# A change to a kernel

A Trainium2 kernel in raw Bass. Each change is traced through the code before it is run; then its result is given, and at the end why.

## The inputs

From the reference program:

~~~python
D_MODEL = 2048
BATCH = 1
SEQ = 512
DEPTH = 1
CTX_LEN = 256
GRID_W = 64
D_MIX = D_MODEL
D_GDN = D_MIX // 2
D_RWKV = D_MIX - D_GDN
GDN_HEAD = 128
GDN_HEADS = D_GDN // GDN_HEAD
RWKV_HEAD = 64
RWKV_HEADS = D_RWKV // RWKV_HEAD
CONV_K = 5
CHUNK = 64
LORA_W = 96
LORA_A = 96
EPS = 1e-6
GN_EPS = 64e-5
GDN_COLS = 4 * D_GDN + 4 * GDN_HEADS
RWKV_SHIFT_COLS = 3 * D_RWKV + 2 * LORA_W + 2 * LORA_A
RWKV_COLS = RWKV_SHIFT_COLS + D_RWKV
IN_COLS = GDN_COLS + RWKV_COLS
_first_inputs = first_inputs
_narrow_inputs = first_inputs
D_MIX_2 = D_MODEL
HEAD_DIM = 64
D_ATTN = D_MIX_2 // 2
D_CONV = D_MIX_2 - D_ATTN
N_Q_HEADS = D_ATTN // HEAD_DIM
N_KV_HEADS = 4
GQA_GROUP = N_Q_HEADS // N_KV_HEADS
D_KV = N_KV_HEADS * HEAD_DIM
WINDOW = 128
BLOCK = 128
CONV_WIDTH = 31
CONV_GROUPS = D_CONV // HEAD_DIM
N_BUCKETS = 32
MAX_DISTANCE = 128
LN_EPS = 1e-5
ALPHA = (2.0 * DEPTH) ** 0.25
BETA = (8.0 * DEPTH) ** -0.25
D_IN = sum(SPLIT_SIZES)
_first_inputs_2 = second_inputs
def setup_inputs(seed=0):
    out = dict(first_inputs(seed))
    for name, value in second_inputs(seed + 1).items():
        if name != "x":
            out[name + "_2"] = value
    return out
def setup_inputs(seed=0):
    import zlib
    import numpy as np
    out = dict(_drawn_inputs(seed))
    spreads = {}
    factors = {'sinks_2': 2.88, 'conv_b_2': 8.0}
    for name, (base, spread) in spreads.items():
        noise = np.random.default_rng([zlib.crc32(name.encode()), seed]).standard_normal(out[name].shape)
        drawn = base * np.exp(spread * noise) if base else spread * noise
        out[name] = jnp.asarray(drawn.astype(out[name].dtype))
    for name, factor in factors.items():
        out[name] = (out[name] * factor).astype(out[name].dtype)
    return out
~~~

## The kernel

This version passes the check below. Parts that the changes do not touch are left out, as marked.

~~~python
import math
from contextlib import ExitStack
import concourse.bass as bass
from concourse import mybir
F32 = mybir.dt.float32
F32R = mybir.dt.float32r
ALU = mybir.AluOpType
ACT = mybir.ActivationFunctionType
AX_X = mybir.AxisListType.X
P = 128
D = 2048
KT = D // P
LAT, CTX = 512, 256
TOK = LAT + CTX
GH = 8
PAIRS = 8
# ... lines 17 to 20 left out
UN = 6
# ... lines 22 to 37 left out
def program(nc, io, out):
    ctx = ExitStack()
    with ctx:
        def sb(name, shape, dtype=F32, scope=ctx):
            return scope.enter_context(nc.sbuf_tensor(name, shape, dtype))
        def pb(name, shape):
            return ctx.enter_context(nc.psum_tensor(name, shape, F32))
        def sem(name):
            return ctx.enter_context(nc.semaphore(name))
# ... lines 47 to 57 left out
        first, work = ctx.enter_context(ExitStack()), ctx.enter_context(ExitStack())
        hT = mixers.enter_context(nc.sbuf_tensor("hT", [P, KT, TOK], F32, side="right"))
        ring = sb("ring", [P, RING, HK, P], scope=first)
        arena = sb("arena", [P, io["arena"]], scope=first)
# ... lines 62 to 83 left out
        ydram = nc.dram_tensor("ydram", [16, P, LAT], F32, kind="Internal").ap()
# ... lines 85 to 87 left out
        at = [0]
        def carve(*shape):
            n = 1
            for s in shape:
                n *= s
            v = env["arena"][:, at[0]:at[0] + n]
            at[0] += n
            assert at[0] <= env["arena"].shape[1], at[0]
            if len(shape) == 1:
                return v
            names = "abcd"[:len(shape)]
            return v.rearrange("p (" + " ".join(names) + ") -> p " + " ".join(names),
                               **{k: s for k, s in zip(names[1:], shape[1:])})
        S = {}
# ... lines 102 to 108 left out
        rk_d = nc.dram_tensor("rk_d", [PAIRS, 2, 3, P, 2, UN, 64], F32, kind="Internal").ap()
        rx_d = nc.dram_tensor("rx_d", [PAIRS, 2, P, 2, UN, 64], F32, kind="Internal").ap()
        rv_d = nc.dram_tensor("rv_d", [PAIRS, 2, P, 2, UN, 64], F32, kind="Internal").ap()
        re_d = nc.dram_tensor("re_d", [PAIRS, 2, P, 2, UN], F32, kind="Internal").ap()
        rb_d = nc.dram_tensor("rb_d", [PAIRS, P, LAT], F32, kind="Internal").ap()
        rz_d = nc.dram_tensor("rz_d", [PAIRS, P, LAT], F32, kind="Internal").ap()
# ... lines 115 to 122 left out
                env["arena"] = sb("arena_b", [P, GATES], scope=gates_work)
# ... lines 124 to 129 left out
                env["arena"] = sb("arena_p", [P, WORK], scope=halves_of_h)
            if prefixes == "rg":
                halves_of_h.close()
                env["arena"] = sb("arena_r", [P, CORE], scope=work)
# ... lines 134 to 140 left out
                env["arena"] = sb("arena2", [P, io["arena"] - KT * LAT - 4 * HK * P])
# ... lines 142 to 148 left out
    io, hT, par, cst, gate, mod2, carve, pr = (e[k] for k in ("io", "hT", "par", "cst", "gate", "mod2", "carve", "pr"))
    S, pj, xu, tp8, ones, ident, rows = (e[k] for k in ("S", "pj", "xu", "tp8", "ones", "ident", "rows"))
# ... lines 151 to 285 left out
def phase_gates(nc, e):
    io, hT, carve, S, pj, rows = (e[k] for k in ("io", "hT", "carve", "S", "pj", "rows"))
# ... lines 288 to 307 left out
    with nc.Block() as block:
# ... lines 309 to 356 left out
        def _(dve):
# ... lines 358 to 383 left out
            for d in range(2):
                first = 15 if d else 0
# ... lines 386 to 428 left out
def delta_core(nc, e, free):
    io, S, xu, tp, pjl, pjc, ident, ones, lmask, incl, pr = (
        e[k] for k in ("io", "S", "xu", "tp", "pjl", "pjc", "ident", "ones", "lmask", "incl", "pr"))
# ... lines 432 to 437 left out
        at, view = [0], free[name]
        def carve(*shape):
            n = 1
            for s in shape:
                n *= s
            at[0] += n
            assert at[0] <= view.shape[1], (name, at[0], view.shape[1])
            return shaped(view[:, at[0] - n:at[0]], *shape) if len(shape) > 1 else view[:, at[0] - n:at[0]]
        return carve
    soon, carve, last = carver("soon"), carver("then"), carver("last")
    A = soon(3 * TOK + LAT)
    k_a, KB, q_a = A[:, 0:TOK], shaped(A[:, TOK:3 * TOK], 2, TOK), A[:, 3 * TOK:3 * TOK + LAT]
    G = shaped(free["G"], 2, TOK)
    ET = shaped(free["ET"], 2, UN, P)
# ... lines 452 to 455 left out
    T = carve(2, UN, P)
# ... lines 457 to 459 left out
    KL = [carve(2, UN, P) for _ in range(2)]
# ... lines 461 to 473 left out
    NT, NX = 8, 6
    def size(l):
        return 8 << l
    def delta_sync(sp):
        def load_a(a):
            if a:
                sp.wait_ge(S["g_mt"], a)
                sp.wait_ge(S["g_d"], a)
            sp.dma_start(A, ga_d[a]).then_inc(S["g_la"], 16)
            for d in range(2):
                sp.dma_start(G[:, d, 0:LAT], gate_rows[0, d, a, 0:LAT].partition_broadcast(P)).then_inc(S["g_lg"], 16)
                sp.dma_start(G[:, d, LAT:TOK], gate_rows[0, d, a, GC:GT].partition_broadcast(P)).then_inc(S["g_lg"], 16)
# ... lines 486 to 697 left out
    def delta_vector(dve):
# ... lines 699 to 703 left out
        def start(a, n):
# ... lines 705 to 717 left out
            elif n == 1:
                dve.wait_ge(S["g_e"], 2 * a + 2)
                for d in range(2):
                    dve.wait_ge(S["g_lt"], 2 * a + d + 1)
                    dve.tensor_tensor(LT[a % 2][:, d], tp[:, d], ET[:, d], ALU.mult).then_inc(S["g_ltc"], 1)
            elif n == 2:
# ... lines 724 to 727 left out
                for d in range(2):
                    dve.tensor_tensor(MT[a % 3][:, d], tp[:, 0, 0:4], ET[:, d, 0:4], ALU.mult).then_inc(S["g_mtc"], 1)
# ... lines 730 to 738 left out
        def invert(b, n):
# ... lines 740 to 758 left out
            elif n in (G_VALUES, G_KEYS):
                w = n - G_VALUES
                dve.wait_ge(S["g_vk"], 2 * b + w + 1)
                for d in range(2):
                    dst, c = (KL[b % 2][:, d], tail[b % 3][:, d]) if w else (bV[b % 2][:, d], gc[:, b, 2 + d])
                    dve.tensor_tensor(dst, tp[:, w], c.unsqueeze(2).to_broadcast([P, UN, P]), ALU.mult).then_inc(S["g_vkc"], 1)
# ... lines 765 to 817 left out
        def rest(heads_out):
# ... lines 819 to 825 left out
            dve.wait_ge(S["r_st"], 1 + 16 * PAIRS)
# ... lines 827 to 837 left out
def stream(sp, e, src, half, tiles, start=0):
# ... lines 839 to 845 left out
def split_weights(pool, e, done, loaded, first, halves_n):
    S, ring, w_loaded, w_used = (e[k] for k in ("S", "ring", "w_loaded", "w_used"))
    hi, lo = e["parts"]
    one = e["ones"][:, 0:1].to_broadcast([P, HK * P])
    with pool.Fori(0, halves_n // RING) as i:
        for s in range(RING):
# ... lines 852 to 854 left out
            pool.wait_ge(S[done], DONE + first + i * RING + s - 1)
            pool.tensor_tensor(h, w, one, ALU.mult).then_inc(S[done + "h"], 1)
            pool.wait_ge(S[done + "h"], first + i * RING + s + 1)
            pool.tensor_tensor(l, w, h.bitcast(F32), ALU.subtract).then_inc(w_used, 1)
def column_tile(pe, e, done, lat, ready, each=None):
    S, high, low, w_used = (e[k] for k in ("S", "high", "low", "w_used"))
    w_high, w_low = e["parts"]
    for hf in range(2):
# ... lines 863 to 869 left out
            ah, al = high[:, kk], low[:, kk]
            pe.matmul(lat, wh[:, c], ah, start=kk == 0, stop=False)
            pe.matmul(lat, wh[:, c], al, start=False, stop=False)
            last = pe.matmul(lat, wl[:, c], ah, start=False, stop=kk == KT - 1)
# ... lines 874 to 885 stand in the diff
        eng.dma_start(e["lb_d"][:, g].rearrange("u (i j) -> i u j", j=16),
                      LT[s].rearrange("p d u t -> p (d u) t")[:, :, at:at + 16]).then_inc(S[q + "_h1"], 16)
def blocks_in(sp, e, S, q, a, LBr, LB):
    sp.wait_ge(S[q + "_h1"], 128 * a + 128)
    for d, dst in enumerate((LBr[0:48], LB[64:112])):
        sp.dma_start(dst, e["lb_d"][6 * d:6 * d + 6].rearrange("u g c -> (u g) c")).then_inc(S[q + "_h2"], 16)
# ... lines 892 to 906 left out
def begin_blocks(dve, S, q, a, ZB, first):
    if not first:
# ... lines 909 to 935 left out
def half_tile(pe, e, lat, ctxp, s, hf):
    high, low, wh, wl = (e[k] for k in ("high", "low", "wh", "wl"))
    for k in range(HK):
        kk = hf * HK + k
        for n, (w, a) in enumerate(((wh, high), (wh, low), (wl, high))):
            first, final = kk == 0 and n == 0, kk == KT - 1 and n == 2
# ... lines 942 to 945 left out
def split_high(act, e, n):
    S = e["S"]
    act.wait_ge(S[f"p_w{n % 2}"], n // 2 * 16 + 16)
    if n >= RING:
        act.wait_ge(S["p_done"], n - RING + 1)
    act.activation(e["wh"][:, n % RING], e["ring2"][:, n % 2], ACT.Copy).then_inc(S["p_hi"], 1)
def split_low(dve, e, n):
    S = e["S"]
    dve.wait_ge(S["p_hi"], n + 1)
    dve.tensor_tensor(e["wl"][:, n % RING], e["ring2"][:, n % 2], e["wh"][:, n % RING].bitcast(F32), ALU.subtract).then_inc(S["p_split"], 1)
# ... lines 956 to 969 left out
def phase_proj(nc, e):
    io, carve, S, pj, xu, tp8, blk, istk, rst, RP, pr = (
        e[k] for k in ("io", "carve", "S", "pj", "xu", "tp8", "blk", "istk", "rst", "RP", "pr"))
    C, cst, unused = (e[k] for k in ("C", "cst", "unused"))
    rk_d, rx_d, rv_d, re_d, rb_d, rz_d = (e[k] for k in ("rk_d", "rx_d", "rv_d", "re_d", "rb_d", "rz_d"))
# ... lines 975 to 1008 left out
    def streams_stored(engine):
        engine.wait_ge(S["p_out"], 1 + PAIRS * (OUT[0] + OUT[1]))
        engine.wait_ge(S["p_vs"], 1 + PAIRS * 80)
        engine.wait_ge(S["p_bz"], 1 + PAIRS * 16)
        engine.wait_ge(S["p_zs"], 1 + PAIRS * 16)
# ... lines 1014 to 1019 left out
    with nc.Block() as block:
# ... lines 1021 to 1025 left out
        def _(sp):
            def halves_of(t, n0, n1):
                for n in range(n0, n1):
                    src = io["w_lr"][bass.ds(t + n // 2, 1), :, n % 2 * HK:(n % 2 + 1) * HK].rearrange("a p k c -> p (a k) c")
                    if not isinstance(t, int) or t * 2 + n >= 2:
                        sp.wait_ge(S["p_split"], t * 2 + n - 1)
                    sp.dma_start(e["ring2"][:, n % 2], src).then_inc(S[f"p_w{n % 2}"], 16)
            def lora_up(i):
                for d in range(2):
                    src = io["w_lup"][bass.ds(i, 1), :, d * 2 * P:(d + 1) * 2 * P].rearrange("a p c -> p (a c)")
                    sp.dma_start(lw[d][0:LORA].rearrange("p b c -> p (b c)"), src).then_inc(S["p_lw"], 16)
            def store_streams(i, d):
                sp.wait_ge(S["p_x"], i * 2 + d + 1)
                for hh in range(2):
                    for c, n, s0 in r_segs(d, hh):
                        for q, src in enumerate((sg, bb, kd)):
                            sp.dma_start(rk_d[bass.ds(i, 1), hh, q, :, d, s0:s0 + n].rearrange("a p u t -> p (a u) t"),
                                         src[:, 64 * c:64 * (c + n)].rearrange("p (u t) -> p u t", t=64)).then_inc(S["p_out"], 16)
                        sp.dma_start(re_d[bass.ds(i, 1), hh, :, d, s0:s0 + n].rearrange("a p u -> p (a u)"),
                                     eg[:, c:c + n]).then_inc(S["p_out"], 16)
                    c, n, s0 = r_segs(d, hh)[0]
                    n = min(n, r_lat(hh))
                    sp.dma_start(rx_d[bass.ds(i, 1), hh, :, d, s0:s0 + n].rearrange("a p u t -> p (a u) t"),
                                 gi[:, 64 * c:64 * (c + n)].rearrange("p (u t) -> p u t", t=64)).then_inc(S["p_out"], 16)
            def store_values(i):
                sp.wait_ge(S["p_vc"], i * 2 + 2)
# ... lines 1052 to 1141 left out
                    half_tile(pe, e, lats[b][:, 0:LAT], ctxs[b][:, 0:CTX] if ctx else None, 2 * b + hf, hf).then_inc(S["p_done"], 1)
# ... lines 1143 to 1219 left out
        def _(act):
# ... lines 1221 to 1230 left out
            def scaled(h, j):
                src, dst = raws[j], mixed[j]
# ... lines 1233 to 1407 left out
        def _(dve):
# ... lines 1409 to 1433 left out
            def sums(i, d):
                back = slice(None, None, -1 if d else 1)
                dve.wait_ge(S["p_sg"], 1 + i * 4 + 2 * d + 2)
                for n0 in (0, 384):
                    link(dve.tensor_tensor_scan(cs[:, n0:n0 + 384][:, back], rst[d][:, back], sg[:, n0:n0 + 384][:, back], 0.0, ALU.mult, ALU.add))
                dve.tensor_tensor(sg, cs, sg, ALU.subtract).then_inc(S["p_cs"], 1)
            def streams(i, d):
                dve.wait_ge(S["p_ka"], i * 2 + d + 1)
# ... lines 1442 to 1445 left out
                else:
                    dve.wait_ge(S["p_zs"], 1 + i * 16 + 16)
                    link(dve.tensor_copy(kds, kd[:, 0:LAT]))
                dve.wait_ge(S["p_ex"], i * 2 + d + 1)
# ... lines 1450 to 1454 left out
                dve.tensor_tensor(gi[:, 0:LAT], r, gi[:, 0:LAT], ALU.mult).then_inc(S["p_x"], 1)
# ... lines 1456 to 1512 left out
            def period(i):
                m = 16 + 8 * i
                dve.wait_ge(S["p_rt"], i * 2 + 2)
# ... lines 1516 to 1521 left out
                if i == PAIRS - 1:
                    dve.wait_ge(S["p_lo"], 2 * PAIRS)
# ... lines 1524 to 1529 left out
                dve.wait_ge(S["p_x"], i * 2 + 2)
                dve.scalar_tensor_tensor(kds, r, prm(i, R_RK), kds, ALU.mult, ALU.mult).then_inc(S["p_rk"], 1)
# ... lines 1532 to 1536 left out
                dve.wait_ge(S["p_bs"], i + 1)
                dve.tensor_tensor(kds, v[:, 0:LAT], up[0][:, 0:LAT], ALU.mult).then_inc(S["p_bv"], 1)
                dve.wait_ge(S["p_bv"], 1 + i + 1)
# ... lines 1540 to 1548 left out
            dve.memset(eps[:], 1e-6).then_inc(S["p_v0"], 1)
            dve.memset(VX[:], 0.0).then_inc(S["p_v0"], 1)
# ... lines 1551 to 1563 left out
            for j in range(4):
                x = (raw_k, raw_v)[j % 2]
                weights(2 * j + 4)
                dve.wait_ge(S["p_ev"], j + 1)
                link(dve.tensor_scalar(lora[part, j], x[part], lc[part, j, 0:1], None, ALU.mult))
                shift(dve, lora[:, j], x, lc[:, j], 6, part)
                shift(dve, lora[:, j], x, lc[:, j], 4, part).then_inc(S["p_mix"], 1)
# ... lines 1571 to 1576 left out
            mixes(0, 1, "p_kr")
            weights(16)
            mixes(0, 2, "p_mv")
# ... lines 1580 to 1584 left out
            dve.wait_ge(S["p_mix"], 4)
            dve.wait_ge(S["p_split"], 2 * TILES)
OUT_DVE, OUT_ACT, OUT_AT = (0, 2, 4, 9), (0, 2, 4, 11), 7
def phase_rwkv(nc, e):
    io, carve, S, pj, xu, tp8, istk, RP = (
        e[k] for k in ("io", "carve", "S", "pj", "xu", "tp8", "istk", "RP"))
    rk_d, rx_d, rv_d, re_d, rb_d, rz_d, ydram, unused = (
# ... lines 1592 to 1601 stand in the diff
    RX, MB, MC = ([carve(2, NL[hh], 64) for hh in range(2)] for _ in range(3))
    eg = [carve(2, UN) for _ in range(2)]
    Xs = carve(2, UN, 32)
    e["at"][0] = max(e["at"][0], at_set + 19800)
# ... lines 1606 to 1620 left out
    arena = e["arena"]
    free = dict(Z=Z, LBr=LBr, LB=LB, ZBr=ZBr, ZB=ZB, tm=tm, bmask=bmask[:, 0:8], soon=soon, G=G, LT=delta_LT, ET=ET,
                then=arena[:, at_set:at_out], last=arena[:, at_out:at_kept])
    delta_sync, delta_tensor, delta_scalar, delta_vector = delta_core(nc, e, free)
    csk, acc = e["csk"], e["arena"][:, CORE - 16 * 512:].rearrange("p (g c) -> p g c", c=512)
# ... lines 1626 to 1630 left out
    HEADS = (slice(0, 64), slice(64, 128))
    MERGE = 3
    NT, NX = 2 * MERGE, 2 * MERGE - 2
# ... lines 1634 to 1638 left out
    def slot(hh, j, d):
        return r_slots(d, hh).index(chunk(hh, j, d))
    def lmask64(level, d):
        at = 12 + 2 * 2 * 64 + ((level - 4) * 2 + d) * 32
        return bmask[:, at:at + 32]
    def load_set(eng, a, there):
        i, hh = a // 2, a % 2
        eng.dma_start(RX[hh][:].rearrange("p d u t -> p d (u t)"), rx_d[i, hh, :, :, 0:NL[hh]].rearrange("p d u t -> p d (u t)")).then_inc(there, 16)
        eng.dma_start(KX[hh][:].rearrange("p d u t -> p (d u t)"), rk_d[i, hh, 0].rearrange("p d u t -> p (d u t)")).then_inc(there, 16)
        eng.dma_start(V[hh][:].rearrange("p d u t -> p (d u t)"), rv_d[i, hh].rearrange("p d u t -> p (d u t)")).then_inc(there, 16)
        eng.dma_start(eg[hh][:].rearrange("p d u -> p (d u)"), re_d[i, hh].rearrange("p d u -> p (d u)")).then_inc(there, 16)
    def set_there(eng, a):
        if a:
            eng.wait_ge(S["r_lp"], a * SET)
        else:
            eng.wait_ge(S["r_ls"], SET)
# ... lines 1655 to 1658 left out
    with nc.Block() as block:
        @block.gpsimd
        def _(pool):
            for n, name in enumerate(("r_y", "r_st")):
                pool.memset(unused[:, n:n + 1], 0.0).then_inc(S[name], 1)
            for x in range(256):
                if x >= LATE:
                    pool.wait_ge(S["r_lu"], x - LATE + 1)
                pool.dma_start(late[:, x % LATE], io["w_ada"][8 + x // 16, :, x % 16]).then_inc(S[f"r_lw{x % LATE}"], 16)
        @block.sync
# ... lines 1669 to 1675 stand in the diff
                sp.wait_ge(S["r_y"], 1 + i)
                sp.dma_start(bv[:], rb_d[i]).then_inc(S["r_lb"], 16)
                sp.dma_start(z[:], rz_d[i]).then_inc(S["r_lb"], 16)
            def blocks_there(a):
                sp.wait_ge(S["r_pa"], a * 2 + 2)
                blocks_out(sp, e, S, "r", a, LT[a % 2], range(4))
                blocks_in(sp, e, S, "r", a, LBr, LB)
            def blocks_back(a):
                inverse_out(sp, e, S, "r", a, ZBr, ZB)
# ... lines 1685 to 1698 stand in the diff
        @block.tensor
        def _(pe):
            delta_start, delta_rest = delta_tensor(pe)
            def done(last, sem):
                for ins in last:
# ... lines 1704 to 1713 stand in the diff
                if name == "BT":
# ... lines 1715 to 1732 stand in the diff
                                          start=True, stop=True) for hs in HEADS]
# ... lines 1734 to 1741 stand in the diff
                        last = [pe.matmul(o[hs, d, u], T[hs, d, u] if l else TT[a % 2][hs, d, u], istk[hs], start=True, stop=True)
                                for hs in HEADS]
# ... lines 1744 to 1753 stand in the diff
                        last = [pe.matmul(o[hs, d, u], LT[a % 2][hs, d, u], T[hs, d, u], start=True, stop=True) for hs in HEADS]
                    done(last, "r_x")
            def right(a, l):
                o = bank(a, f"right{l}")
                for d in range(2):
                    pe.wait_ge(S["r_xs"], a * NX + (l - 1) * 2 + d + 1)
                    for u in range(UN):
# ... lines 1761 to 1773 stand in the diff
                    right(a, R_RIGHT.index(n) + 1)
            def scan(i, hh, fill):
                m = i * 2 + hh
                O = outs[i % 2]
                for j in range(UN):
                    at = [(d, chunk(hh, j, d), slot(hh, j, d)) for d in range(2)]
                    if j == 0:
                        set_there(pe, m)
                        pe.wait_ge(S["r_tt"], m * NT + NT)
                    for d, c, u in at:
                        for hs in HEADS:
                            pe.matmul(W_[hs, d], LC[hh][hs, d, u], V[hh][hs, d, u], start=d == 0, stop=False, skip_group_check=True)
                    pe.wait_ge(S["r_s"], states_by(m, j))
                    for d, c, u in at:
                        last = [pe.matmul(W_[hs, d], KX[hh][hs, d, u], St[hs, d], start=False, stop=True, skip_group_check=True) for hs in HEADS]
                    done(last, "r_w")
                    for d, c, u in at:
                        for hs in HEADS:
                            pe.matmul(DS_[hs, d], CT[hh][hs, d, u], V[hh][hs, d, u], start=d == 0, stop=False, skip_group_check=True)
                    for d, c, u in at:
                        for hs in HEADS:
                            pe.matmul(DS_[hs, d], istk[hs], St[hs, d], start=False, stop=False, skip_group_check=True)
                    for d, c, u in at:
                        if c < 8:
                            begins = hh == 0 and j == 4 and d == 0
                            if begins and i >= 2:
                                pe.wait_ge(S["r_y"], i)
                            for hs in HEADS:
                                pe.matmul(O[hs, c], RX[hh][hs, d, u], St[hs, d], start=begins, stop=False, skip_group_check=True)
                            for hs in HEADS:
                                pe.matmul(O[hs, c], MC[hh][hs, d, u], V[hh][hs, d, u], start=False, stop=False, skip_group_check=True)
                    fill(3 * j)
                    pe.wait_ge(S["r_wc"], m * 6 + j + 1)
# ... lines 1807 to 1810 left out
                    pe.wait_ge(S["r_sac"], m * 6 + j + 1)
# ... lines 1812 to 1815 left out
                    for d, c, u in at:
                        if c < 8:
                            done([pe.matmul(O[hs, c], MB[hh][hs, d, u], SA[j % 2][hs, d], start=False, stop=True, skip_group_check=True)
                                  for hs in HEADS], "r_o")
                    fill(3 * j + 2)
            def heads_out(i):
                pe.wait_ge(S["r_yx"], i + 1)
                for c in range(8):
                    last = [pe.matmul(outs[i % 2][hs, c], Oc[hs, c], istk[hs], start=True, stop=True) for hs in HEADS]
                done(last, "r_yt")
            def pair(i, more, first=False):
                def fill0(n):
                    prepare(i * 2 + 1, n)
                    if n == OUT_AT and not first:
# ... lines 1830 to 1837 left out
            products(0)
# ... lines 1839 to 1841 left out
            for i in range(1, PAIRS - 1):
                pair(i, True)
            pair(PAIRS - 1, False)
            delta_rest(lambda: heads_out(PAIRS - 1))
# ... lines 1846 to 1868 stand in the diff
                    for d in range(2):
# ... lines 1870 to 1875 stand in the diff
                    act.wait_ge(S["r_w"], m * 12 + 2 * j + 2)
                    if j:
                        act.wait_ge(S["r_sa"], m * 12 + 2 * j)
                    act.activation(W[:], W_, ACT.Copy, scale=-1.0).then_inc(S["r_wc"], 1)
                    if j == 0 and m + 1 < 2 * PAIRS:
                        load_set(act, m + 1, S["r_lp"])
                    for n in range(3 * j, 3 * j + 3):
                        fill(n)
            def heads_out(i, n):
                if n == 0:
                    act.wait_ge(S["r_oc"], i + 1)
                    act.activation(osq[:].rearrange("p c t -> p (c t)"), Oc[:].rearrange("p c t -> p (c t)"), ACT.Square).then_inc(S["r_sq"], 1)
                elif n == 1:
                    act.wait_ge(S["r_vr"], i + 1)
                    act.activation(rstd[:], rstd[:], ACT.Sqrt, bias=eps[:], scale=1.0 / 64).then_inc(S["r_sd"], 1)
                elif n == 2:
                    act.wait_ge(S["r_lb"], i * 32 + 32)
                    act.activation(zs[:], z[:], ACT.Sigmoid).then_inc(S["r_zs"], 1)
                else:
                    act.wait_ge(S["r_y"], 1 + i + 1)
                    act.dma_start(ydram[i + 8], ybuf[:]).then_inc(S["r_st"], 16)
            def pair(i, more, first=False):
                def fill0(n):
                    if n in OUT_ACT and not first:
                        heads_out(i - 1, OUT_ACT.index(n))
# ... lines 1901 to 1917 left out
        def _(dve):
            delta_start, delta_rest = delta_vector(dve)
            n_ = [0]
            def link(ins):
                n_[0] += 1
                ins.then_inc(S["r_v"], 1)
                dve.wait_ge(S["r_v"], n_[0])
            dve.memset(eps[:], 64e-5).then_inc(S["r_v0"], 1)
            dve.memset(LB, 0.0).then_inc(S["r_v0"], 1)
            dve.wait_ge(S["r_v0"], 2)
            dve.wait_ge(S["r_b16"], 16)
            def group(a, name, n):
                hh, o = a % 2, bank(a, name)
                dve.wait_ge(S["r_q"], a * 6 + 2 * n + 2)
                dst, mask, nu = {"LC": (LC, strict64, UN), "MB": (MB, incl64, NL[hh]), "MC": (MC, incl64, NL[hh])}[name]
                dve.tensor_tensor(dst[hh][:], o[:, :, 0:nu], mask.unsqueeze(2).to_broadcast([P, 2, nu, 64]), ALU.mult).then_inc(S["r_pd"], 1)
            def spread(a):
                dve.wait_ge(S["r_h4"], 64 * a + 64)
                dve.tensor_tensor(TT[a % 2][:].rearrange("p d u (b j) -> p (d u) b j", j=16),
                                  Z[:].rearrange("p d u j -> p (d u) j").unsqueeze(2).to_broadcast([P, 2 * UN, 4, 16]),
                                  bmask[:, 8:12].unsqueeze(1).unsqueeze(3).to_broadcast([P, 2 * UN, 4, 16]), ALU.mult).then_inc(S["r_t"], 2)
            def blocks(a, n):
                if n == R_TURNED:
                    begin_blocks(dve, S, "r", a, ZB, a == 0)
                    blocks_turn(dve, S, "r", a, LBr, LB)
                for k in R_STEPS.get(n, ()):
                    step_blocks(dve, S, "r", a, k, LB, ZB, tm)
# ... lines 1945 to 1955 stand in the diff
                    for d in range(2):
                        dve.wait_ge(S["r_x"], a * 2 * NX + (l - 1) * 4 + 2 * d + 2)
                        mk = lmask64(l + 3, d).rearrange("p (n b) -> p n b", b=b).unsqueeze(1).to_broadcast([P, UN, 32 // b, b])
                        dve.tensor_tensor(Xs[:, d].rearrange("p u (n b) -> p u n b", b=b), halves(o[:, d], b, d), mk, ALU.mult).then_inc(S["r_xs"], 1)
                if n in R_RIGHT:
                    l = R_RIGHT.index(n) + 1
                    b, o = 8 << l, bank(a, f"right{l}")
                    for d in range(2):
                        dve.wait_ge(S["r_u"], a * 2 * NX + (l - 1) * 4 + 2 * d + 2)
                        v = halves(T[:, d], b, d)
                        dve.tensor_tensor(v, v, o[:, d, :, 0:32].rearrange("p u (n b) -> p u n b", b=b), ALU.add).then_inc(S["r_t"], 1)
            def later(m, n):
                which = 0 if m < 4 else 2
                at = sum(LATER.get(q, 0) for q in range(n))
                for k in range(at, at + LATER.get(n, 0)):
                    c, a = csk[:, 3 * k + which:3 * k + which + 1], acc[:, m]
                    dve.wait_ge(S[f"r_lw{k % LATE}"], m * (256 // LATE) + k // LATE * 16 + 16)
                    if k == 0:
                        dve.tensor_scalar(a, late[:, k % LATE], c, None, ALU.mult).then_inc(S["r_lu"], 1)
                    else:
                        dve.wait_ge(S["r_lu"], m * 16 + k)
                        dve.scalar_tensor_tensor(a, late[:, k % LATE], c, a, ALU.mult, ALU.add).then_inc(S["r_lu"], 1)
            def scan(i, hh, fill):
                m = i * 2 + hh
                egs = eg[hh][:].rearrange("p d u -> p (d u)")
                for j in range(UN):
# ... lines 1982 to 1986 left out
                    dve.wait_ge(S["r_sa"], m * 12 + 2 * j + 2)
                    dve.tensor_copy(SA[j % 2][:], SA_).then_inc(S["r_sac"], 1)
                    fill(3 * j + 1)
                    later(m, 3 * j + 1)
                    dve.wait_ge(S["r_ds"], m * 12 + 2 * j + 2)
                    dve.tensor_tensor(St[:], DS_, egs[:, u0:u1 + 1:u1 - u0].unsqueeze(2).to_broadcast([P, 2, 64]), ALU.mult).then_inc(S["r_s"], 1)
                    fill(3 * j + 2)
                    later(m, 3 * j + 2)
            def heads_out(i, n):
                O, yT = outs[i % 2], outs[i % 2].rearrange("p c t -> p (c t)")
                if n == 0:
                    dve.wait_ge(S["r_o"], outs_by(2 * i + 1))
# ... lines 1999 to 2001 left out
                    dve.tensor_tensor(Oc[:], O, mean.unsqueeze(2).to_broadcast([P, 8, 64]), ALU.subtract).then_inc(S["r_oc"], 1)
                elif n == 1:
                    dve.wait_ge(S["r_sq"], i + 1)
                    dve.tensor_reduce(rstd[:], osq[:], AX_X, ALU.add).then_inc(S["r_vr"], 1)
                elif n == 2:
                    dve.wait_ge(S["r_sd"], i + 1)
                    link(dve.reciprocal(rstd[:], rstd[:]))
                    dve.tensor_tensor(Oc[:], Oc[:], rstd.unsqueeze(2).to_broadcast([P, 8, 64]), ALU.mult).then_inc(S["r_yx"], 1)
                    dve.wait_ge(S["r_zs"], i + 1)
                    link(dve.tensor_tensor(z[:], z[:], zs[:], ALU.mult))
                else:
                    dve.wait_ge(S["r_yt"], 2 * i + 2)
                    link(dve.scalar_tensor_tensor(bv[:], yT, rp[:, R_GG:R_GG + 1], bv[:], ALU.mult, ALU.add))
                    dve.wait_ge(S["r_st"], 1 + i * 16)
                    dve.scalar_tensor_tensor(ybuf[:], bv[:], rp[:, R_GB:R_GB + 1], z[:], ALU.add, ALU.mult).then_inc(S["r_y"], 1)
            def pair(i, more, first=False):
# ... lines 2018 to 2026 stand in the diff
                def fill1(n):
                    if more:
                        prepare(i * 2 + 2, n)
                        blocks(i * 2 + 3, n)
                    else:
                        delta_start(0, n)
                if i:
                    dve.wait_ge(S["r_s"], i * 13)
                dve.memset(St[:], 0.0).then_inc(S["r_s"], 1)
                scan(i, 0, fill0)
                scan(i, 1, fill1)
            for n in range(18):
# ... lines 2039 to 2044 stand in the diff
            pair(PAIRS - 1, False)
            delta_rest(lambda n: heads_out(PAIRS - 1, n))
def phase_out(nc, e):
    io, carve, S, pj, gate, mod2, pr, ones = (e[k] for k in ("io", "carve", "S", "pj", "gate", "mod2", "pr", "ones"))
# ... lines 2049 to 2171 left out
def phase_two(nc, e):
    io, ring, carve, S, pj, xu, tp8, pr, ones, ident, mod2, out = (
        e[k] for k in ("io", "ring", "carve", "S", "pj", "xu", "tp8", "pr", "ones", "ident", "mod2", "out"))
# ... lines 2175 to 2218 left out
    with nc.Block() as block:
# ... lines 2220 to 2263 left out
        def _(pe):
# ... lines 2265 to 2270 left out
            for i in range(4):
# ... lines 2272 to 2277 left out
                def scores(h):
                    if h >= 2:
                        pe.wait_ge(S["n_at"], i * 2 + h // 2)
                    hs = slice(64 * (h % 2), 64 * (h % 2) + 64)
# ... lines 2282 to 2294 left out
                def values(h):
# ... lines 2296 to 2298 left out
                    hs = slice(64 * (h % 2), 64 * (h % 2) + 64)
# ... lines 2300 to 2379 left out
        def _(act):
# ... lines 2381 to 2404 left out
            for i in range(4):
# ... lines 2406 to 2426 left out
                T = 8 * i
# ... lines 2428 to 2513 left out
        def _(dve):
# ... lines 2515 to 2540 left out
            def unit(u):
# ... lines 2542 to 2659 left out
            norm_rows(KT, X, 8, 2)
PHASES = [(phase_mod, "a"), (phase_gates, "b"), (phase_proj, "pq"), (phase_rwkv, "rg"),
          (phase_out, "o"), (phase_two, "nz")]
SEMS = """a_par a_cst a_rows a_zero a_add a_x a_sig a_sq a_ss a_eps a_rt a_scl a_xn a_h a_hc a_cs a_mc a_d a_used a_row a_turn a_w0 a_w1 a_w2 a_w3 a_w4 a_w5 a_w6 a_w7
b_h b_l b_z b_w b_out b_scan b_x b_p b_tr b_ea b_y b_v b_gc b_ex b_eg
g_b16 g_d g_ds g_e g_la g_lc g_lg g_lt g_ltc g_lv g_m g_mt g_mtc g_o g_oo g_rt g_s g_sa g_sac g_sh g_md g_sq g_ss g_st g_t g_tr g_tt g_u g_v g_v0 g_vk g_vkc g_w g_wc g_x g_xs g_y g_z g_h1 g_h2 g_h3 g_h4 g_fl g_fb g_zm
q_conv q_nc q_nl q_ns q_pre q_ps q_rc q_rows q_rw q_sig q_silu q_sq q_ss q_st q_v0 q_vs q_zs q_zz q_tr
p_bs p_bv p_bz p_cs p_done p_ev p_ex p_hi p_ka p_kr p_lo p_lw p_mix p_mv p_out p_pre p_rk p_rt p_sg p_split p_sq p_ss p_th p_v p_v0 p_vc p_vs p_vt p_vx p_w0 p_w1 p_x p_zs r_b16 r_ds r_la r_lb r_ls r_lp r_m r_o r_oc r_p r_pa r_pe r_q r_s r_sa r_sac r_sd r_sq r_st r_t r_tr r_tt r_u r_v r_v0 r_vr r_w r_wc r_x r_xs r_y r_yt r_yx r_z r_zero r_zs r_lu r_lw0 r_lw1 r_lw2 r_lw3 r_h1 r_h2 r_h3 r_h4 r_fl r_fb r_zm r_pd
o_y0 o_y1 o_y2 o_y3 o_y4 o_y5 o_y6 o_y7 o_w o_x o_xx o_r o_ss o_sq o_v o_rt o_n o_h o_b o_bd o_bm o_done o_doneh o_yh o_yl o_hh o_hl
n_done n_doneh n_hi n_vt n_ysh n_ysl n_xa n_xs n_pw n_kv n_dup n_ev n_at n_sc n_p n_tr n_pt n_pv n_y n_ks n_cv n_m n_x n_u n_v0 n_v
z_g z_gm z_xs z_s z_sq z_ss z_u z_y z_r z_c z_rt z_n z_i z_m z_rr z_o z_st""".split()
def constants():
    import numpy as np
    cols, at, n = [], {}, 0
    def add(name, a):
        nonlocal n
        a = np.asarray(a, np.float32).reshape(P, -1)
        at[name] = n
# ... lines 2678 to 2825 left out
~~~

## The check

Each version is built for the chip and then run in the instruction-level simulator with its race detector on. The run must end, and the outputs must be finite and agree with the reference within bounds. A version can fail by a data race, a semaphore race, a deadlock, NaN or inf, wrong values, a read of memory that it has not written, or a refusal by the build. The simulator fills memory that was never written with NaN and refuses most reads of bytes that still belong to an earlier tile.

## Change 1, to the kernel above

~~~diff
--- before.py
+++ after.py
@@ -874,12 +874,12 @@
         last.then_inc(S[done], 1)
 STEPS = 15
 LATE = 4
-LATER = {0: 1, 1: 2, 5: 2, 6: 1, 7: 2, 8: 2, 9: 2, 10: 1, 11: 1, 17: 2}
-R_STEPS = {12: range(0, 3), 13: range(3, 6), 14: range(6, 9), 15: range(9, 12), 16: range(12, 15)}
-R_BT, R_CT, R_LC, R_MB, R_MC, R_SPREAD, R_NEXT, R_TURNED, R_DONE = 0, 2, 1, 3, 4, 4, 8, 12, 17
-R_TURN, R_LEFT, R_RIGHT = (5, 9, 12), (6, 10), (7, 11)
+LATER = {0: 1, 2: 1, 3: 1, 4: 2, 5: 1, 6: 1, 8: 1, 9: 1, 13: 2, 14: 2, 15: 1, 16: 1, 17: 1}
+R_STEPS = {5: range(0, 2), 6: range(2, 4), 7: range(4, 6), 8: range(6, 8), 9: range(8, 10), 11: range(10, 13), 12: range(13, 15)}
+R_SPREAD, R_BT, R_NEXT, R_LC, R_CT, R_MB, R_MC, R_TURNED, R_DONE = 0, 0, 1, 2, 4, 6, 9, 5, 12
+R_TURN, R_LEFT, R_RIGHT = (1, 7, 11), (3, 8), (5, 10)
 R_ORDER_OF = {name: n for n, name in enumerate(
-    ("BT", "LC", "CT", "MB", "MC", "turn0", "left1", "right1", "next", "turn1", "left2", "right2", "turn2"))}
+    ("BT", "turn0", "next", "LC", "left1", "CT", "right1", "MB", "turn1", "left2", "MC", "right2", "turn2"))}
 def blocks_out(eng, e, S, q, a, LT, of):
     for g in of:
         s, at = slice(16 * g, 16 * g + 16), 16 * g % LT.shape[3]
@@ -1592,10 +1592,10 @@
         e[k] for k in ("rk_d", "rx_d", "rv_d", "re_d", "rb_d", "rz_d", "ydram", "unused"))
     NL = [r_lat(0), r_lat(1)]
     unit = 2 * UN * P
-    soon, G, delta_LT = carve(3 * unit), carve(unit), carve(unit)
-    at_key = e["at"][0]
-    KA, BX, CX, T = (carve(2, UN, 64) for _ in range(4))
-    ET = e["arena"][:, at_key:at_key + unit]
+    KA, BX, CX = ([carve(2, UN, 64) for _ in range(2)] for _ in range(3))
+    soon = e["arena"][:, 0:3 * unit]
+    G, delta_LT, ET = carve(unit), carve(unit), carve(unit)
+    T = carve(2, UN, 64)
     LT = [carve(2, UN, 64) for _ in range(2)]
     at_set = e["at"][0]
     KX, V, BT, CT, LC, TT = ([carve(2, UN, 64) for _ in range(2)] for _ in range(6))
@@ -1669,7 +1669,7 @@
         def _(sp):
             def load_a(a, of=(0, 1, 2)):
                 for q in of:
-                    dst = (KA, BX, CX)[q]
+                    dst = (KA, BX, CX)[q][a % 2]
                     sp.dma_start(dst[:].rearrange("p d u t -> p (d u t)"),
                                  rk_d[a // 2, a % 2, q].rearrange("p d u t -> p (d u t)")).then_inc(S["r_la"], 16)
             def load_rest(i):
@@ -1685,14 +1685,16 @@
                 inverse_in(sp, e, S, "r", a, Z)
             load_a(0, (0, 1))
             sp.dma_start(bmask, io["base16"]).then_inc(S["r_b16"], 16)
+            load_a(1)
             blocks_there(0)
             blocks_back(0)
             for a in range(1, 2 * PAIRS):
                 if a % 2 == 0:
                     load_rest(a // 2 - 1)
-                sp.wait_ge(S["r_q"], a * 6)
-                load_a(a)
                 blocks_there(a)
+                if a + 1 < 2 * PAIRS:
+                    sp.wait_ge(S["r_q"], a * 6)
+                    load_a(a + 1)
                 blocks_back(a)
             load_rest(PAIRS - 1)
             delta_sync(sp)
@@ -1704,10 +1706,12 @@
                     ins.then_inc(S[sem], 1)
             def products(a):
                 o = bank(a - 1, "next")
+                if a:
+                    pe.wait_ge(S["r_pe"], a * 2 - 1)
                 pe.wait_ge(S["r_la"], a * 48 + 48)
                 for d in range(2):
                     for u in range(UN):
-                        last = [pe.matmul(o[hs, d, u], BX[hs, d, u], KA[hs, d, u], start=True, stop=True) for hs in HEADS]
+                        last = [pe.matmul(o[hs, d, u], BX[a % 2][hs, d, u], KA[a % 2][hs, d, u], start=True, stop=True) for hs in HEADS]
                     done(last, "r_p")
             def group(a, name):
                 hh, o = a % 2, bank(a, name)
@@ -1715,18 +1719,15 @@
                     if a:
                         pe.wait_ge(S["r_t"], a * NT)
                 elif name == "LC":
-                    if a:
-                        pe.wait_ge(S["r_tt"], a * NT)
-                    else:
-                        pe.wait_ge(S["r_pa"], 2)
+                    pe.wait_ge(S["r_tt"], a * NT + 2)
                 elif name == "CT":
-                    pe.wait_ge(S["r_pe"], a * 2 + 1)
+                    pe.wait_ge(S["r_pd"], a * 3 + 1)
                 elif name == "MB":
-                    pe.wait_ge(S["r_pd"], a * 3 + 1)
+                    pe.wait_ge(S["r_pe"], a * 2 + 2)
                     set_there(pe, a)
                 else:
-                    pe.wait_ge(S["r_pe"], a * 2 + 2)
-                left, right = {"BT": (BX, None), "CT": (CX, None), "LC": (CX, KA), "MB": (BX, RX[hh]), "MC": (CX, RX[hh])}[name]
+                    pe.wait_ge(S["r_tt"], a * NT + 4)
+                left, right = {"BT": (BX[hh], None), "CT": (CX[hh], None), "LC": (CX[hh], KA[hh]), "MB": (BX[hh], RX[hh]), "MC": (CX[hh], RX[hh])}[name]
                 for d in range(2):
                     for u in range(NL[hh] if name in ("MB", "MC") else UN):
                         last = [pe.matmul(o[hs, d, u], left[hs, d, u], istk[hs] if right is None else right[hs, d, u],
@@ -1734,8 +1735,12 @@
                 done(last, "r_p" if right is None else "r_q")
             def turn_back(a, l):
                 o = bank(a, f"turn{l}")
-                if l == 0:
-                    pe.wait_ge(S["r_pd"], a * 3 + 2)
+                if l == 0 and a:
+                    pe.wait_ge(S["r_tt"], a * NT)
+                elif l == 0:
+                    pe.wait_ge(S["r_pa"], 2)
+                elif l == 2:
+                    pe.wait_ge(S["r_pd"], a * 3 + 3)
                 for d in range(2):
                     pe.wait_ge(S["r_t"], a * NT + l * 2 + d + 1)
                     for u in range(UN):
@@ -1744,10 +1749,12 @@
                     done(last, "r_tr")
             def left(a, l):
                 o = bank(a, f"left{l}")
-                if l == 1:
-                    pe.wait_ge(S["r_pd"], a * 3 + 3)
+                if l == 2:
+                    pe.wait_ge(S["r_pd"], a * 3 + 2)
                 elif a + 1 < 2 * PAIRS:
                     pe.wait_ge(S["r_pa"], (a + 1) * 2 + 2)
+                else:
+                    pe.wait_ge(S["r_pe"], a * 2 + 1)
                 for d in range(2):
                     pe.wait_ge(S["r_tt"], a * NT + (l - 1) * 2 + d + 1)
                     for u in range(UN):
@@ -1761,13 +1768,15 @@
                         last = [pe.matmul(o[hs, d, u, 0:32], TT[a % 2][hs, d, u], Xs[hs, d, u], start=True, stop=True) for hs in HEADS]
                     done(last, "r_u")
             def prepare(a, n):
-                for at, name in ((R_BT, "BT"), (R_LC, "LC"), (R_CT, "CT"), (R_MB, "MB"), (R_MC, "MC")):
+                if n == R_BT:
+                    group(a, "BT")
+                if n in R_TURN:
+                    turn_back(a, R_TURN.index(n))
+                if n == R_NEXT and a + 1 < 2 * PAIRS:
+                    products(a + 1)
+                for at, name in ((R_LC, "LC"), (R_CT, "CT"), (R_MB, "MB"), (R_MC, "MC")):
                     if n == at:
                         group(a, name)
-                if n == R_NEXT and a + 1 < 2 * PAIRS:
-                    products(a + 1)
-                if n in R_TURN:
-                    turn_back(a, R_TURN.index(n))
                 if n in R_LEFT:
                     left(a, R_LEFT.index(n) + 1)
                 if n in R_RIGHT:
@@ -1846,23 +1855,21 @@
         @block.scalar
         def _(act):
             delta_start, delta_rest = delta_scalar(act)
-            act.dma_start(CX[:].rearrange("p d u t -> p (d u t)"), rk_d[0, 0, 2].rearrange("p d u t -> p (d u t)")).then_inc(S["r_la"], 16)
+            act.dma_start(CX[0][:].rearrange("p d u t -> p (d u t)"), rk_d[0, 0, 2].rearrange("p d u t -> p (d u t)")).then_inc(S["r_la"], 16)
             load_set(act, 0, S["r_ls"])
             act.wait_ge(S["r_v0"], 2)
             def products(a):
                 o = bank(a - 1, "next")
                 for d in range(2):
-                    act.wait_ge(S["r_p"], a * 8 + 2 * d + 2)
+                    act.wait_ge(S["r_p"], a * 8 + 2 * d if a else 2 * d + 2)
                     act.activation(LT[a % 2][:, d], o[:, d], ACT.Copy).then_inc(S["r_pa"], 1)
                 act.wait_ge(S["r_pa"], a * 2 + 2)
                 blocks_out(act, e, S, "r", a, LT[a % 2], range(4, 8))
             def prepare(a, n):
                 if n in (R_BT, R_CT):
                     dst, name = (BT, "BT") if n == R_BT else (CT, "CT")
-                    act.wait_ge(S["r_p"], a * 8 + (6 if n == R_BT else 8))
+                    act.wait_ge(S["r_p"], a * 8 + (6 if n == R_BT else 12 if a + 1 < 2 * PAIRS else 8))
                     act.activation(dst[a % 2][:], bank(a, name), ACT.Copy).then_inc(S["r_pe"], 1)
-                if n == R_NEXT and a + 1 < 2 * PAIRS:
-                    products(a + 1)
                 if n in R_TURN:
                     l = R_TURN.index(n)
                     o, b = bank(a, f"turn{l}"), 8 << l
@@ -1870,6 +1877,8 @@
                         act.wait_ge(S["r_tr"], a * 2 * NT + l * 4 + 2 * d + 2)
                         t, s = (halves(TT[a % 2][:, d], b, 1 - d), halves(o[:, d], b, 1 - d)) if l else (T[:, d], o[:, d])
                         act.activation(t, s, ACT.Copy).then_inc(S["r_tt"], 1)
+                if n == R_NEXT and a + 1 < 2 * PAIRS:
+                    products(a + 1)
             def scan(i, hh, fill):
                 m = i * 2 + hh
                 for j in range(UN):
@@ -1945,11 +1954,11 @@
                 if n == R_DONE:
                     inverse_turn(dve, S, "r", a, ZBr, ZB)
             def prepare(a, n):
+                if n == R_SPREAD:
+                    spread(a)
                 for q, (at, name) in enumerate(((R_LC, "LC"), (R_MB, "MB"), (R_MC, "MC"))):
                     if n == at:
                         group(a, name, q)
-                if n == R_SPREAD:
-                    spread(a)
                 if n in R_LEFT:
                     l = R_LEFT.index(n) + 1
                     b, o = 8 << l, bank(a, f"left{l}")
@@ -2018,9 +2027,6 @@
                 def fill0(n):
                     if n in OUT_DVE and not first:
                         heads_out(i - 1, OUT_DVE.index(n))
-                    if first and n < 3:
-                        for q in range(R_TURNED + 2 * n, R_TURNED + 2 * n + 2):
-                            blocks(1, q)
                     prepare(i * 2 + 1, n)
                     if more:
                         blocks(i * 2 + 2, n)
@@ -2039,6 +2045,7 @@
                 blocks(0, n)
             for n in range(18):
                 prepare(0, n)
+                blocks(1, n)
             pair(0, True, True)
             for i in range(1, PAIRS - 1):
                 pair(i, True)
~~~

### Trace

1. Hunks in order.
 - The schedule constants change: `R_TURNED` goes 12 → 5, `R_DONE` 17 → 12, `R_NEXT` 8 → 1. The block steps, `LATER` and the bank order `R_ORDER_OF` are rearranged.
 - `KA, BX, CX` become pairs carved first; `soon` is an overlay from column 0; `ET` gets its own unit.
 - `load_a` writes slot `a % 2`.
 - Sync issues `load_a(1)` right after set 0 and bmask. Later loads go one set ahead, between `blocks_there` and `blocks_back`.
 - PE `products` gains a wait on `r_pe`. The groups, `turn_back` and `left` get new waits on `r_tt`, `r_pd`, `r_pe`, `r_pa`. `prepare` is reordered.
 - ACT uses `CX[0]`, new `r_p` thresholds, and copies `products` after the turn.
 - DVE runs `spread` before its groups. The special first trip of `blocks(1, q)` goes, and `blocks(1, n)` moves into the priming loop.

2. Overlay and space. Six carves of 2·6·64 = 768 columns give 4608, and `3 * unit` = 3·1536 = 4608, so `soon` covers exactly the six slots. Columns before `T` go from 5·1536 = 7680 plus 3·768 for the keys to 4608 + 3·1536 = 9216, against 7680 + 2304 = 9984 before. `at_set` therefore falls by 768, and the arena does not grow here.

3. `r_p` counts. `products` adds 4 (2 per direction); a `BT` or `CT` group adds 2. On PE, products(0) reaches 4, BT(0) 6, products(1) 8 and 10, CT(0) 12, BT(1) 14, products(2) 16 and 18. ACT waits `a * 8 + 2 * d` = 8, 10 for a=1; `a * 8 + 6` = 14 for BT(1); CT(0) waits 12. For a=15, BT is 126 and CT 128 = 120 + 8. All agree.

4. `r_t`, `r_tt`, `r_pe`. With NT=6, LC waits `r_tt` a·6+2 after turn 0 and MC waits a·6+4 after turn 1 at n=7. products(1) waits `r_pe` ≥ 1, BT(0)'s copy, which ACT does at n=0. products(2) waits 3, BT(1)'s copy. These waits have producers earlier in order.

5. Slot reuse. For a=1, `sp.wait_ge(S["r_q"], a * 6)` gives 6, all of set 0's LC, MB and MC. Then `load_a(2)` overwrites slot 0. Its other readers, products(0), BT(0) and CT(0), precede MC(0) on PE, and the Trainium skill's tensor page says matmuls complete in program order. Slot reuse closes.

6. Can the first `r_la` wait be met by the wrong loads? Sync now issues `load_a(0, (0, 1))`, +32, then bmask on `r_b16`, then `load_a(1)`, +48, with no wait between. ACT issues `CX[0]`, +16. PE's products(0) does `pe.wait_ge(S["r_la"], a * 48 + 48)`, that is 48. Up to 96 can now be in flight while 48 is awaited. KA[1], BX[1] and CX[1] alone give 48, or KA[0], BX[0] and KA[1] without ACT's `CX[0]`. Previously `load_a(1)` stood behind `r_q >= 6`, so only the three set-0 loads could meet it.

7. Does queue order rescue it? The Trainium skill's page on DMA states that completion is not FIFO per issuing engine, and warns that two DMAs in flight sharing one semaphore let a wait pass early on the later one's increments. ACT's load is also on another queue. So the wait has ambiguous increments, and `matmul(... BX[0] ..., KA[0] ...)` can run before its bytes land. Neighbouring code keeps in-flight slots on separate semaphores (`r_lw0..3`). The suspicion stands.

8. Do later loads repeat this? `load_a(2)` follows `r_q >= 6`; by then PE has passed products(1), which waited for 96. `load_a(3)` follows `r_q >= 12`, after products(2) waited for 144. Only the start is ambiguous.

9. Progress in the steady state. Sync at a=4 runs `load_rest(1)`, whose first line is `sp.wait_ge(S["r_y"], 1 + i)` = 2, before `blocks_there(4)`. `r_y` is 1 from the memset and 2 only after heads_out(0, 3). DVE does that in pair 1, fill0, at n=9, since `OUT_DVE` = (0, 2, 4, 9) is unchanged. In the same fill0, `blocks(i * 2 + 2, n)` is blocks(4, n), and it now starts at n=5 through `R_TURNED`. It needs LBr from `blocks_in(4)`, which Sync has not issued. The wait inside `begin_blocks`/`blocks_turn` is in left-out lines, but LBr is filled only by that load. So DVE at 5 waits for Sync, and Sync waits for DVE at 9. At the old n=12 this was satisfied.

10. Priming loop. blocks(1, 5) follows prepare(0, 5). Sync's `blocks_there(1)` needs `r_pa` ≥ 4 from ACT at n=1, with no `r_y` in front. `r_q >= 6` before `blocks_back(1)` comes at n=9, before `R_DONE` = 12. Set 1 makes progress.

11. Weighing. Two faults remain: the shared `r_la` at the very start of the phase, and the circular wait in pair 1 between `load_rest(1)` and blocks(4, 5). The first is present whatever the timing, because nothing orders load_a(1)'s increments with the wait for 48, and it is executed two scans' worth of work before the stall. The race detector should therefore meet it first, as a semaphore race. The hang is the next candidate, and a data race on BX[0]/KA[0] is the same fault under another name.

Verdict before the run: it fails with a semaphore race (chance of passing: 3 in 100).

### Result

The version failed with a semaphore race.

~~~text
SemaphoreRace: PE (I-8764) waits for semaphore $153 r_la >= 48, which can be met by SP (I-8147) (incremented it to 16), Activation (I-19653) (incremented it to 32), SP (I-8148) (incremented it to 48) and also by SP (I-8150) (incremented it to 64), SP (I-8151) (incremented it to 80), SP (I-8152) (incremented it to 96): on hardware the wait may pass after either.
~~~

## Trying a fix

Step 6 found it: PE's 48 is `products(0)`; 16, 32, 48 are set 0's loads, 64, 80, 96 the early `load_a(1)`. It belongs behind `blocks_there(0)`, whose `r_pa` wait follows that matmul. Step 9's circle also needs `load_rest` behind `blocks_there(a)`.

~~~diff
--- before.py
+++ after.py
@@ -1686,11 +1686,11 @@
             load_a(0, (0, 1))
             sp.dma_start(bmask, io["base16"]).then_inc(S["r_b16"], 16)
+            blocks_there(0)
             load_a(1)
-            blocks_there(0)
             blocks_back(0)
             for a in range(1, 2 * PAIRS):
+                blocks_there(a)
                 if a % 2 == 0:
                     load_rest(a // 2 - 1)
-                blocks_there(a)
                 if a + 1 < 2 * PAIRS:
                     sp.wait_ge(S["r_q"], a * 6)
~~~

`r_pa` at 2 follows PE's wait for 48, so set 1's increments come after it. `load_rest(1)` now waits for `r_y` at n=9 with LBr already requested for n=5, and `blocks_back(4)` needs only n=12. Counts and space stay. The remaining risk is the `soon` overlay: delta loads outside `A` rest on left-out lines and might touch CX[1] before MC(15) has read it. Chance of passing: 83 in 100.

The patched version passed the check.

The pass confirms that the two moves together clear the reported race and that the phase ends; it was not run on a chip. The first move cures the race. Set 1's load gives up its overlap with the start: it now also waits for `r_h1` inside `blocks_there(0)`, which is later than `r_pa` at 2 requires. Later loads stay one set ahead. The `load_rest` move was not tested alone, and the forecast's risk in `soon` rested on left-out lines.

## Why change 1 failed

The message names the increments that can meet the wait, and the Trainium skill's page on DMA gives the reason: completion is not FIFO per issuing engine, and DMAs in flight on one semaphore fill each other's count. An increment that the wait did not count is safe when it is ordered after that wait, or after the increments that the wait counted; `load_a(1)` was ordered after neither. Before the change `sp.wait_ge(S["r_q"], a * 6)` gave that order by holding `load_a(1)` behind set 0's groups. A chip could run the matmuls on stale operands (not run).

The trace in hindsight. The forecast was right. Step 6 decided it, with 96 increments possible against a wait for 48, and step 7 tied it to completion order. Step 8 recounts correctly too: 96 and 144 are waited for before `load_a(2)` and `load_a(3)` can add ambiguity.

Step 9's hang rests partly on the left-out bodies of `begin_blocks` and `blocks_turn`, and the failing run ended before it: likely, not shown by a run. The patched version does not have that cycle, because `load_rest` follows `blocks_there(a)`. At a=4 the blocks are loaded for n=5, and the wait for `r_y` 2 is met at n=9, before `R_DONE` = 12.

To carry over. When a change double-buffers a load and issues the next set early, list for each wait every DMA increment on the shared semaphore that can arrive before the wait passes, other queues included. An increment that the wait did not count makes a race only if it is ordered neither after the wait nor after the increments that the wait counted.
